# A change to a kernel

A Trainium2 kernel in raw Bass. Each change is traced through the code before it is run; then its result is given, and at the end why.

## The inputs

From the reference program:

~~~python
D_MODEL = 1024
BATCH = 1
SEQ = 256
DEPTH = 2
HYENA_WIDTH = D_MODEL // 2
HYENA_ORDER = 2
SHORT_CONV = 3
FILTER_EMB = 33
FILTER_HIDDEN = 64
HYENA_TARGET = 1e-2
FAST_DECAY_PCT = 0.3
SLOW_DECAY_PCT = 1.5
N_DIFF_HEADS = 4
DIFF_HEAD_DIM = 64
DIFF_V_DIM = 2 * DIFF_HEAD_DIM
QK_WIDTH = N_DIFF_HEADS * 2 * DIFF_HEAD_DIM
ATTN_WIDTH = N_DIFF_HEADS * DIFF_V_DIM
ROPE_THETA = 10000.0
Q_BLOCK = 128
N_BRANCHES = 2
IN_WIDTH = 3 * HYENA_WIDTH + 2 * QK_WIDTH + ATTN_WIDTH + N_BRANCHES * D_MODEL
D_FF = 2752
N_EXPERTS = 8
TOP_K = 2
MOE_BLOCK = 128
N_DENSE = (DEPTH + 1) // 2
N_MOE = DEPTH // 2
RMS_EPS = 1e-6
kernel_name = "hybrid_hyena_diffattn_moe_encoder"
F32 = jnp.float32
~~~

The reference program's inputs, by name, type and shape:

~~~text
x: float32 [1, 256, 1024]
norm_mix: float32 [2, 1024]
w_in: float32 [2, 1024, 5120]
conv_w: float32 [2, 3, 1536]
w_f1: float32 [2, 33, 64]
b_f1: float32 [2, 64]
freq1: float32 [2, 64]
w_f2: float32 [2, 64, 64]
b_f2: float32 [2, 64]
freq2: float32 [2, 64]
w_f3: float32 [2, 64, 2048]
hy_bias: float32 [2, 2, 512]
q_norm: float32 [2, 64]
k_norm: float32 [2, 64]
lam_q1: float32 [2, 64]
lam_k1: float32 [2, 64]
lam_q2: float32 [2, 64]
lam_k2: float32 [2, 64]
subln_g: float32 [2, 128]
w_hy_o: float32 [2, 512, 1024]
w_at_o: float32 [2, 512, 1024]
w_out: float32 [2, 1024, 1024]
norm_ffn: float32 [2, 1024]
w_dense_gate: float32 [1, 1024, 2752]
w_dense_up: float32 [1, 1024, 2752]
w_dense_down: float32 [1, 2752, 1024]
w_router: float32 [1, 1024, 8]
w_moe_gate: float32 [1, 8, 1024, 2752]
w_moe_up: float32 [1, 8, 1024, 2752]
w_moe_down: float32 [1, 8, 2752, 1024]
~~~

## The kernel

This version passes the check below. Parts that the changes do not touch are left out, as marked.

~~~python
from contextlib import ExitStack
import numpy as np
import concourse.bass as bass
from concourse import mybir
ALU = mybir.AluOpType
ACT = mybir.ActivationFunctionType
AX_X = mybir.AxisListType.X
F32 = mybir.dt.float32
F32R = mybir.dt.float32r
I32 = mybir.dt.int32
P = 128
D = 1024
T = 256
TB = T // P
DEPTH = 2
HW = D // 2
KD = D // P
NH, DH, DV = 4, 64, 128
FE, FH = 33, 64
FF = 2752
NE, TOPK = 8, 2
EPS = 1e-6
SLAB = 2048
RAW_SLOTS, SPLIT_SLOTS = 6, 3
CHUNK = 256
NCH = FF // CHUNK
TAIL = FF - NCH * CHUNK
MIX_SLABS = 28
FFN_SLABS = 36
CAP = 96
XTRA = (T * TOPK) // (CAP + 1)
NBLK = NE + XTRA
SLOT_ROWS = -(-(NBLK + 2) * CAP // P) * P
FIRST = {("mix", 0): 0, ("ffn", 0): MIX_SLABS, ("mix", 1): MIX_SLABS + FFN_SLABS,
         ("ffn", 1): 2 * MIX_SLABS + FFN_SLABS}
STAGES = [("mix", 0), ("ffn", 0), ("mix", 1), ("ffn", 1)]
LENGTH = {"mix": MIX_SLABS, "ffn": FFN_SLABS}
def raw_place(stage, p):
    return p + (RAW_SLOTS - MIX_SLABS % RAW_SLOTS if stage[0] == "mix" else 0)
def raw_slot(stage, p):
    return raw_place(stage, p) % RAW_SLOTS
def width_of(stage, p):
    return 4 * CHUNK if stage[0] == "ffn" and p < 4 else SLAB
FFN_WIDTHS = [4 * CHUNK] * 4 + [SLAB] * 27 + [8 * TAIL] * 2 + [SLAB, D]
SLAB_AT = [P * sum(FFN_WIDTHS[:p]) for p in range(FFN_SLABS)] + [3 * FF * D]
def uses_before(stage):
    total = [0] * RAW_SLOTS
    for s in STAGES[:STAGES.index(stage)]:
        for p in range(LENGTH[s[0]]):
            total[raw_slot(s, p)] += 1
    return total
def raw_value(stage, p):
    before = sum(raw_slot(stage, q) == raw_slot(stage, p) for q in range(p))
    return 16 * (uses_before(stage)[raw_slot(stage, p)] + before + 1)
def back(stage, p):
    every = [(s, q) for s in STAGES[:3] + [("ffn", 1)] for q in range(LENGTH[s[0]])]
    n = every.index((stage, p))
    return next((b for b in range(1, n + 1) if raw_slot(*every[n - b]) == raw_slot(stage, p)), None)
CHUNKS = ["v", "x1", "q", "x2", "k", "av", "g0", "g1", "g2", "g3"]
COLUMN = {"x1": 0, "x2": 512, "v": 1024, "q": 1536, "k": 2048, "av": 2560,
          "g0": 3072, "g1": 3584, "g2": 4096, "g3": 4608}
PLAN = [("hf0", [0, 1, 2, 3]), ("ht", [4, 5, 6, 7]), ("ft0", [0, 1, 2, 3]),
# ... lines 63 to 71 left out
PLAN_MOE = [("rt", [0, 1]), ("pos", [1])]
NEXT_HIDDEN = {"mT": ("n1", [4]), "wo1": ("n2", [6])}
def plan(layer):
    steps = [("f1", [0]), ("f2", [1])] if layer == 0 else []
    for step in PLAN:
        if layer + 1 < DEPTH and step[0] in NEXT_HIDDEN:
            steps.append(NEXT_HIDDEN[step[0]])
        steps.append(step)
    return steps + (PLAN_MOE if layer == 1 else [])
BANKS = dict(plan(0) + plan(1))
LAST_SLAB = {}
# ... lines 83 to 85 left out
def turns(counted):
    count, out = [0] * 8, {}
    for layer in range(DEPTH):
        for step, banks in plan(layer):
            for b in banks:
                count[b] += int(counted(step))
                out[layer, step, b] = count[b]
    return out
FILLS = turns(lambda step: step not in LAST_SLAB)
DRAINS = turns(lambda step: 1)
ROUND = 12582912.0
TWO_PI = (6.28125, 0.0019350051879882812, 3.019916050561733e-07)
PI_BELOW = 3.1415925
Q_FIRST = [0, NCH + 1]
LAMBDA_INIT = [0.8 - 0.6 * float(np.exp(-0.3 * layer)) for layer in range(DEPTH)]
PAR_CONV, PAR_GM, PAR_GF, PAR_QN, PAR_KN, PAR_SUB = 0, 36, 44, 52, 116, 180
PAR_N = PAR_SUB + DV
MOEC_TRI, MOEC_ONES, MOEC_TRIL, MOEC_E, MOEC_BASE, MOEC_BACK = 0, P, 2 * P, 2 * P + 64, 2 * P + 72, 2 * P + 80
MOEC_IOTA = 2 * P + 88
MOEC_N = MOEC_IOTA + CAP
def trunk(nc, x_in, slabs, par_d, lamv_d, wf1_d, wf2_d, bf_d, wf3_d, hyb_d, nffn_d, wr_d,
          cst_d, dft_d, decay_d, zt_d, moec_d, slot_h, slot_y, out):
    ctx = ExitStack()
    def sb(name, shape, dt=F32):
        return ctx.enter_context(nc.sbuf_tensor(name, shape, dt))
    def region(name, floats, variants):
        found = {}
        for variant in variants:
            inner = ExitStack()
            for n, shape, dt in variant:
                found[n] = inner.enter_context(nc.sbuf_tensor(n, shape, dt))
            assert sum(int(np.prod(s[1:])) for _, s, _ in variant) <= floats, name
            inner.close()
        sb(name, [P, floats])
        return found
    semaphores = {}
    def sem(name):
        if name not in semaphores:
            semaphores[name] = ctx.enter_context(nc.semaphore(name))
        return semaphores[name]
    RAW = sb("raw", [P, RAW_SLOTS, SLAB])
    HI = sb("w_hi", [P, SPLIT_SLOTS, SLAB], F32R)
    LO = sb("w_lo", [P, SPLIT_SLOTS, SLAB], F32R)
    X = sb("x", [P, TB, D])
    HTH = sb("hT_hi", [P, KD, T], F32R)
    HTL = sb("hT_lo", [P, KD, T], F32R)
    TMP = sb("tmp", [P, 1024])
    IDENT = sb("ident", [P, P])
    ROPE = sb("rope", [P, 2, TB, 32])
    PAR = sb("par", [P, PAR_N])
    STAT = sb("stat", [P, 96])
    LAM = sb("lam", [P, 8])
    HALF = sb("minus_half", [P, 16])
    DIAG = TMP[:, 256:512].rearrange("p (t q) -> p t q", t=TB)
    SQUARES = sb("squares", [P, DV])
    R = {}
# ... lines 142 to 169 left out
    FSP = sb("filters", [P, 2, 2, 2, 512])
    HG = FSP[:, 0].rearrange("p a b c -> p a (b c)")
    DFT = sb("dft", [P, 2, 2, TB, P])
    X_SQUARED, UPAD, QT, KT = R["x_squared"], R["upad"], R["qT"], R["kT"]
    CONV, YS = R["conv"], R["ys"]
    XV, QKV, GATES = R["xv"], R["qkv"], R["gates"]
    PS = [ctx.enter_context(nc.psum_tensor(f"bank{b}", [P, 512], F32)) for b in range(8)]
# ... lines 177 to 181 left out
    turned, act_hi_ready, act_lo_ready = sem("act_turned"), sem("act_hi_ready"), sem("act_lo_ready")
    tok_loaded, tok_turned = sem("tok_loaded"), sem("tok_turned")
    g_hi_ready, g_lo_ready = sem("g_hi_ready"), sem("g_lo_ready")
    y_taken, y_free = sem("y_taken"), sem("y_free")
    class Steps:
        def __init__(self, eng, name):
            self.eng, self.own, self.count, self.last = eng, sem(name), 0, None
        def do(self, ins, signal=None, value=None):
            if signal is None:
                self.count += 1
                signal, value = self.own, self.count
            ins.then_inc(signal, 1)
            self.last = (signal, value)
        def settle(self):
            if self.last is not None:
                self.eng.wait_ge(*self.last)
    def event(name, layer):
        return sem(f"{name}_{layer}")
    def wait_filled(eng, layer, step, i):
        b = BANKS[step][i]
        if step in LAST_SLAB:
            eng.wait_ge(slab_used, FIRST["mix", layer] + LAST_SLAB[step] + 1)
        else:
            eng.wait_ge(filled[b], FILLS[layer, step, b])
    def bank(step, i):
        return PS[BANKS[step][i]]
    def gate_up_banks(layer):
        return (lambda tb, parity: PS[2 * parity + tb]) if layer == 0 else (lambda tb, parity: PS[parity])
    def turn_bank(layer, parity):
        return PS[2 * parity] if layer == 0 else PS[2]
    def drain_of(layer, step, i):
        b = BANKS[step][i]
        return drained[b], DRAINS[layer, step, b]
    def wait_drained(eng, layer, step, i):
        eng.wait_ge(*drain_of(layer, step, i))
    S_MAX, S_NEG, S_SUM, S_FAC = (STAT[:, 64 + 4 * i:68 + 4 * i] for i in range(4))
    def router(dve, v, tt, ts, stt):
        vec = nc.vector
        lg, cmp, cmp2, rank = R["lg"], R["cmp"], R["cmp2"], R["rank"]
        sel1, sel2, sel, tv, place, far = (R[k] for k in ("sel1", "sel2", "sel", "tv", "place", "far"))
        cnt, over, jump, nbf, chosen = (R[k] for k in ("cnt", "over", "jump", "nbf", "chosen"))
        tril = R["moec"][:, MOEC_TRIL:MOEC_TRIL + 64].rearrange("p (a b) -> p a b", a=NE)
        base, back_row = (R["moec"][:, at:at + NE] for at in (MOEC_BASE, MOEC_BACK))
        iota = R["moec"][:, MOEC_IOTA:MOEC_IOTA + CAP]
        def flat(ap):
            return ap.rearrange("p a b -> p (a b)")
        def per_token(ap):
            return ap.unsqueeze(1).broadcast_to([P, TB, NE])
        def reduce(dst, src, signal=None, value=None):
            v.do(vec.tensor_reduce(dst, src, AX_X, ALU.add), signal, value)
        v.do(vec.memset(nbf[:, :], 0.0))
        for tb in range(TB):
            wait_filled(dve, 1, "rt", tb)
            reduce(lg[:, tb, :], bank("rt", tb)[:, 0:2 * NE].rearrange("p (a e) -> p e a", a=2), *drain_of(1, "rt", tb))
        for tb in range(TB):
# ... lines 237 to 239 left out
        tt(cmp[:, :, :, :], other, own, ALU.is_gt)
        tt(cmp2[:, :, :, :], other, own, ALU.is_equal)
        v.settle()
        for tb in range(TB):
# ... lines 244 to 248 left out
        v.settle()
        ts(sel1[:, :, :], rank[:, :, :], 0.0, None, ALU.is_equal)
        ts(sel2[:, :, :], rank[:, :, :], 1.0, None, ALU.is_equal)
        v.settle()
        tt(sel[:, :, :], sel1[:, :, :], sel2[:, :, :], ALU.add, sem("sel_ready"), 1)
        tt(cmp[:, :, 0, :], sel1[:, :, :], lg[:, :, :], ALU.mult)
        tt(cmp[:, :, 1, :], sel2[:, :, :], lg[:, :, :], ALU.mult)
        v.settle()
        reduce(tv[:, 0, :], cmp[:, :, 0, :])
        reduce(tv[:, 1, :], cmp[:, :, 1, :])
        v.settle()
        tt(tv[:, 2, :], tv[:, 1, :], tv[:, 0, :], ALU.subtract)
        v.settle()
        tt(tv[:, 2, :], tv[:, 2, :], STAT[:, 4:4 + TB], ALU.mult, sem("top_diff"), 1)
        for tb in range(TB):
            stt(HG[:, tb, :], X[:, tb, :], STAT[:, 4 + tb:5 + tb], R["g_row"][:, :], ALU.mult, ALU.mult,
                sem("h_scaled"), tb + 1)
        wait_filled(dve, 1, "pos", 0)
        counted = bank("pos", 0)[:, 0:TB * NE].rearrange("p (t e) -> p t e", t=TB)
        stt(R["place0"][:, :], counted[:, :, 0], 1.0, sel[:, :, 0].bitcast(F32), ALU.add, ALU.mult)
        total = bank("pos", 0)[:, TB * NE:(TB + 1) * NE]
        ts(over[:, :], total, float(CAP), None, ALU.is_gt)
        v.settle()
        for tb in range(TB):
            ts(R["psel"][:, tb, :], iota, R["place0"][:, tb:tb + 1], None, ALU.is_equal, None, sem("psel_ready"), tb + 1)
        stt(over[:, :], total, float(2 * CAP), over[:, :], ALU.is_gt, ALU.add, *drain_of(1, "pos", 0))
        v.settle()
        reduce(nbf[:, 0:1], over[:, :])
        tt(place[:, :, :], counted, per_token(base), ALU.add)
        ts(far[:, :, :], counted, float(CAP), None, ALU.is_ge)
        v.settle()
        ts(nbf[:, 0:1], nbf[:, 0:1], float(NE), None, ALU.add)
        tt(cmp[:, 0, :, :], over[:, :].unsqueeze(1).broadcast_to([P, NE, NE]), tril, ALU.mult)
        v.settle()
        v.do(vec.tensor_copy(R["nbi"][:, :], nbf[:, :]), sem("blocks_known"), 1)
        reduce(cnt[:, :], cmp[:, 0, :, :])
        v.settle()
        stt(jump[:, :], cnt[:, :], float(CAP), back_row, ALU.mult, ALU.add)
        v.settle()
        tt(far[:, :, :], far[:, :, :], per_token(jump[:, :]), ALU.mult)
# ... lines 289 to 295 left out
        v.settle()
        v.do(vec.tensor_copy(R["rowi"][:, :, :], R["rowf"][:, :, :]), sem("rows_known"), 1)
    def router_rest(dve, v, tt, ts, stt):
        vec = nc.vector
        tv, cnt, over, oh, prod, nbf = (R[k] for k in ("tv", "cnt", "over", "oh", "prod", "nbf"))
        erow = R["moec"][:, MOEC_E:MOEC_E + NE]
        tt(R["end"][:, :], cnt[:, :], over[:, :], ALU.add)
        v.settle()
        for j in range(XTRA):
            ts(R["within"][:, j, :], R["end"][:, :], float(j), None, ALU.is_gt)
        v.settle()
        for j in range(XTRA):
            stt(oh[:, j, :], cnt[:, :], float(j), R["within"][:, j, :], ALU.is_le, ALU.mult)
        v.settle()
        tt(prod[:, 0:XTRA, :], oh[:, 0:XTRA, :], erow.unsqueeze(1).broadcast_to([P, XTRA, NE]), ALU.mult)
        v.settle()
        v.do(vec.tensor_reduce(nbf[:, NE:NBLK], prod[:, 0:XTRA, :], AX_X, ALU.add))
        v.settle()
        v.do(vec.tensor_copy(R["nbe"][:, :], nbf[:, :]), sem("experts_known"), 1)
        dve.wait_ge(sem("top_exp"), 1)
        ts(tv[:, 4, :], tv[:, 3, :], 1.0, None, ALU.add)
        v.settle()
        v.do(vec.reciprocal(tv[:, 5, :], tv[:, 4, :]))
        v.settle()
        tt(tv[:, 6, :], tv[:, 3, :], tv[:, 5, :], ALU.mult)
    def load_hidden(eng, layer):
        for dst, src in ((R["zT"][:, :], zt_d), (R["wf1"][:, :], wf1_d[layer]), (R["bf"][:, :], bf_d[layer]),
                         (R["wf2"][:, :], wf2_d[layer])):
            eng.dma_start(dst, src).then_inc(event("hidden_loaded", layer), 16)
    def load_parameters(eng, layer):
        for dst, src in ((R["lamv"][:, :, :].rearrange("p a b -> p (a b)"),
                          lamv_d[layer:layer + 1, :].to_broadcast([P, 4 * DH])),
                         (R["wf3"][:, :], wf3_d[layer]),
                         (R["decay"][:, :, :, :].rearrange("p a b c -> p (a b c)"), decay_d),
                         (R["hyb"][:, :], hyb_d[layer:layer + 1, :]),
                         (PAR[:, :], par_d[layer])):
            eng.dma_start(dst, src).then_inc(event("par_loaded", layer), 16)
    block = ctx.enter_context(nc.Block())
    @block.sync
    def _(sp):
        def put(slot, dst, src, free):
            if free is not None:
                sp.wait_ge(lo_ready, free)
            sp.dma_start(dst, src).then_inc(raw_loaded[slot], 16)
# ... lines 340 to 346 left out
        for layer in range(DEPTH):
# ... lines 348 to 355 left out
            def slab(e, p, n, at, width, rows=P):
                slot = p % RAW_SLOTS
                put(slot, RAW[0:rows, slot, 0:width],
                    blocks[e, at].rearrange("o (p n) -> p (o n)", p=rows), n - RAW_SLOTS + 1)
            def block_slabs(n0, e, b=None):
                for p in range(4):
                    slab(e, p, n0 + p, slice(p * P * 4 * CHUNK, (p + 1) * P * 4 * CHUNK), 4 * CHUNK)
                with sp.Fori(0, 4) as i:
                    for j in range(6):
                        at = sp.snap(SLAB_AT[4 + j] + 6 * P * SLAB * i)
                        slab(e, 4 + j, sp.snap(n0 + 6 * i) + 4 + j, bass.ds(at, P * SLAB), SLAB)
                if b is not None:
                    sp.wait_ge(sem("slots_filled"), 16 * TOPK * TB)
                    sp.wait_ge(tok_turned, 2 * b + 2)
                    sp.dma_start(R["tok"][0:CAP, :], slot_h[bass.ds(sp.snap(CAP * b + 2 * CAP), CAP), :])\
                        .then_inc(tok_loaded, 16)
                    sp.wait_ge(y_taken, 2 * b + 2)
                    sp.dma_start(slot_y[bass.ds(sp.snap(CAP * b), CAP), :], R["y"][0:CAP, :]).then_inc(y_free, 16)
                for p in range(28, FFN_SLABS):
                    rows = TAIL - P if p == FFN_SLABS - 1 else P
                    slab(e, p, n0 + p, slice(SLAB_AT[p], SLAB_AT[p + 1]), (SLAB_AT[p + 1] - SLAB_AT[p]) // rows, rows)
            if layer == 0:
                block_slabs(first, slice(0, 1))
# ... lines 379 to 390 left out
        sp.wait_ge(y_taken, 2 * nb + 2)
        sp.dma_start(slot_y[bass.ds(sp.snap(CAP * nb), CAP), :], R["y"][0:CAP, :]).then_inc(sem("last_y_stored"), 16)
        out_rows = out.rearrange("(p t) d -> p t d", t=TB)
        for tb in range(TB):
# ... lines 395 to 398 left out
    def _(pool):
        g = Steps(pool, "pool_steps")
        def rstd(layer, name, src, dst, n, width):
            pool.wait_ge(event(f"{name}_ss", layer), 1)
            if width == D:
                g.do(nc.gpsimd.tensor_tensor(dst, src, STAT[:, TB:2 * TB], ALU.add))
                g.settle()
                src = dst
            g.do(nc.gpsimd.tensor_scalar(dst, src, 1.0 / width, EPS, ALU.mult, ALU.add))
            g.settle()
            s = event(f"{name}_rstd", layer)
            g.do(nc.gpsimd.tensor_tensor(dst, dst, HALF[:, 0:n], ALU.pow), s, 1)
        g.do(nc.gpsimd.memset(HALF[:, :], -0.5))
        g.settle()
        for layer in range(DEPTH):
# ... lines 414 to 429 left out
            if layer == 1:
                wait_filled(pool, layer, "yaT", 1)
                pool.dma_start(R["g_row"][:, :], nffn_d.to_broadcast([P, D])).then_inc(sem("moe_loaded"), 16)
                pool.dma_start(R["wr"][:, :, :], wr_d.rearrange("(k p) e -> p k e", p=P)).then_inc(sem("moe_loaded"), 16)
                pool.dma_start(R["moec"][:, :], moec_d).then_inc(sem("moe_loaded"), 16)
# ... lines 435 to 437 left out
        pool.wait_ge(y_free, 32)
        pool.wait_ge(sem("h_scaled"), TB)
        pool.wait_ge(sem("rows_known"), 1)
        for k in range(TOPK):
# ... lines 442 to 445 left out
        for tb in range(TB):
# ... lines 447 to 451 left out
    def _(act):
        a = Steps(act, "act_steps")
        done = [0]
        def copy(dst, src, signal=None, value=None, **kw):
            a.do(nc.scalar.activation(dst, src, ACT.Copy, **kw), signal, value)
        def split(n, slot_value, raw_slot, split_slot, width=SLAB):
            act.wait_ge(raw_loaded[raw_slot], slot_value)
            if not isinstance(n, int) or n >= SPLIT_SLOTS:
                act.wait_ge(slab_used, n - (SPLIT_SLOTS - 1))
            nc.scalar.activation(HI[:, split_slot, 0:width], RAW[:, raw_slot, 0:width], ACT.Copy)\
              .then_inc(hi_ready, 1)
        def split_to(last, stage):
            first = FIRST[stage]
            while done[0] <= min(last, first + LENGTH[stage[0]] - 1):
                n = done[0]
                p = n - first
                split(n, raw_value(stage, p), raw_slot(stage, p), n % SPLIT_SLOTS, width_of(stage, p))
                done[0] += 1
        for layer in range(DEPTH):
            stage = ("mix", layer)
            first = FIRST[stage]
            def ahead(step):
                split_to(first + LAST_SLAB[step] + 2, stage)
            def evac(step, i, dst, src=None, **kw):
                wait_filled(act, layer, step, i)
                copy(dst, bank(step, i)[:, :] if src is None else src, *drain_of(layer, step, i), **kw)
            def squares(i, name):
                tb, half = i // 2, i % 2
                cols = slice(half * 512, (half + 1) * 512)
                a.do(nc.scalar.activation(X_SQUARED[:, tb, cols], X[:, tb, cols], ACT.Square,
                                          accum_out=STAT[:, TB * half + tb:TB * half + tb + 1]),
                     *((event(f"{name}_ss", layer), 1) if i == 3 else (None, None)))
            def sine(which, j):
                act.wait_ge(event("sin_arg", which), j + 1)
                a.do(nc.scalar.activation(R["hdn"][:, j, :], R["rnd"][:, :], ACT.Sin),
                     event("sin_done", which), j + 1)
# ... lines 488 to 580 left out
            def turned_h(i):
                wait_filled(act, layer, "fht", i)
                for j in range(2):
                    kd = 2 * i + j
                    copy(HTH[:, kd, :], bank("fht", i)[:, j * T:(j + 1) * T], event("fht_hi", layer), kd + 1,
                         scale=PAR[:, PAR_GF + kd:PAR_GF + kd + 1])
# ... lines 587 to 610 left out
            def ffn_split(p, n0, r0, width=SLAB):
                split(n0 + p, 16 * (uses[p % RAW_SLOTS] + p // RAW_SLOTS + 1) + r0, p % RAW_SLOTS,
                      (first + p) % SPLIT_SLOTS, width)
            tbs, rows = (TB, P) if layer == 0 else (1, CAP)
            gate_up_bank = gate_up_banks(layer)
            def silu(q, n, parity, width=CHUNK):
                act.wait_ge(slab_used, n + 1)
                if not isinstance(q, int) or q:
                    act.wait_ge(act_done, q)
                for tb in range(tbs):
                    src = gate_up_bank(tb, parity)[0:rows, 0:width]
                    scale = STAT[:, 4 + tb:5 + tb] if layer == 0 else 1.0
                    ins = nc.scalar.activation(R["silu"][0:rows, tb, 0:width], src, ACT.Silu, scale=scale)
                ins.then_inc(silu_done, 1)
            def turned_hi(q, parity):
                act.wait_ge(turned, q + 1)
                nc.scalar.activation(R["act_hi"][:, :, 0:tbs * rows], turn_bank(layer, parity)[:, 0:2 * tbs * rows].rearrange("p (k t) -> p k t", k=2),
                                     ACT.Copy).then_inc(act_hi_ready, 1)
            def clear(table):
                act.dma_start(table.rearrange("(b p) d -> p b d", p=P),
                              X_SQUARED[:, 0, :].unsqueeze(1).broadcast_to([P, SLOT_ROWS // P, D])).then_inc(y_free, 16)
            def turned_tokens_hi(b):
                for i in range(2):
                    act.wait_ge(tok_turned, 2 * b + i + 1)
                    nc.scalar.activation(HTH[:, 4 * i:4 * i + 4, 0:CAP],
                                         PS[6 + i][:, 0:4 * CAP].rearrange("p (k t) -> p k t", k=4), ACT.Copy)\
                        .then_inc(g_hi_ready, 1)
            def take_y(b):
                act.wait_ge(slab_used, FFN_SLABS * b + first)
                act.wait_ge(y_free, 16 * b + 32)
                nc.scalar.activation(R["y"][0:CAP, 0:512], PS[4][0:CAP, :], ACT.Copy).then_inc(y_taken, 1)
            def ffn_block(b, is_moe):
                n0 = act.snap(FFN_SLABS * b + first) if is_moe else first
                r0 = act.snap(16 * (FFN_SLABS // RAW_SLOTS) * b) if is_moe else 0
                qb = act.snap((NCH + 1) * b + Q_FIRST[layer]) if is_moe else Q_FIRST[layer]
                if is_moe:
                    ffn_split(2, n0, r0, 4 * CHUNK)
                ffn_split(3, n0, r0, 4 * CHUNK)
                if is_moe:
                    take_y(b)
                ffn_split(4, n0, r0)
                ffn_split(5, n0, r0)
                silu(qb, n0 + 3, 0)
                ffn_split(6, n0, r0)
                def chunk(p, q, parity, n0, r0, width=SLAB):
                    turned_hi(q - 1, 1 - parity)
                    ffn_split(p + 3, n0, r0, width)
                    silu(q, n0 + p + 1, parity)
                    ffn_split(p + 4, n0, r0, width)
                    ffn_split(p + 5, n0, r0, width)
                if not is_moe:
                    act.wait_ge(sem("zeros_ready"), 1)
                    clear(slot_h)
                with act.Fori(0, 4) as i:
                    n0i, r0i = act.snap(n0 + 6 * i), act.snap(r0 + 16 * i)
                    qi = act.snap(qb + 2 * i)
                    chunk(4, qi + 1, 1, n0i, r0i)
                    chunk(7, qi + 2, 0, n0i, r0i)
                if not is_moe:
                    clear(slot_y)
                turned_hi(qb + NCH - 2, 0)
                ffn_split(31, n0, r0, 8 * TAIL)
                silu(qb + NCH - 1, n0 + 29, 1)
                ffn_split(32, n0, r0, 8 * TAIL)
                ffn_split(33, n0, r0)
                turned_hi(qb + NCH - 1, 1)
                ffn_split(34, n0, r0, D)
                silu(qb + NCH, n0 + 32, 0, TAIL)
                ffn_split(35, n0, r0, D)
                turned_hi(qb + NCH, 0)
                if is_moe:
                    ffn_split(FFN_SLABS, n0, r0, 4 * CHUNK)
                    turned_tokens_hi(b + 1)
                    ffn_split(FFN_SLABS + 1, n0, r0, 4 * CHUNK)
            if layer == 0:
                act.wait_ge(event("norm_ffn_rstd", 0), 1)
                ffn_block(0, False)
                done[0] = FIRST["mix", 1]
            else:
                turned_tokens_hi(0)
                act.wait_ge(sem("blocks_known"), 1)
                nb = act.value_load(R["nbi"][0:1, 0:1], min_val=NE, max_val=NBLK)
                with act.Fori(0, nb) as b:
                    ffn_block(b, True)
                take_y(nb)
    @block.vector
    def _(dve):
        v = Steps(dve, "dve_steps")
        vec = nc.vector
        done = [0]
        def tt(dst, in0, in1, op, signal=None, value=None):
            v.do(vec.tensor_tensor(dst, in0, in1, op), signal, value)
        def ts(dst, in0, s1, s2, op0, op1=None, signal=None, value=None):
            v.do(vec.tensor_scalar(dst, in0, s1, s2, op0, *([op1] if op1 else [])), signal, value)
        def stt(dst, in0, s, in1, op0, op1, signal=None, value=None):
            v.do(vec.scalar_tensor_tensor(out=dst, in0=in0, scalar=s, in1=in1, op0=op0, op1=op1), signal, value)
        def split(n, raw_slot, split_slot, width=SLAB):
            dve.wait_ge(hi_ready, n + 1)
            vec.tensor_tensor(LO[:, split_slot, 0:width], RAW[:, raw_slot, 0:width],
                              HI[:, split_slot, 0:width].bitcast(F32), ALU.subtract).then_inc(lo_ready, 1)
        def split_to(last, stage):
            first = FIRST[stage]
            while done[0] <= min(last, first + LENGTH[stage[0]] - 1):
                n = done[0]
                split(n, raw_slot(stage, n - first), n % SPLIT_SLOTS, width_of(stage, n - first))
                done[0] += 1
        def flat(ap):
            return ap.rearrange("p a b -> p (a b)")
        for layer in range(DEPTH):
            stage = ("mix", layer)
            first = FIRST[stage]
            def sine_arg(which, step, j):
                dve.wait_ge(event("hidden_loaded", which), 4 * 16)
                wait_filled(dve, layer, step, 0)
                arg, rnd = R["arg"][:, :], R["rnd"][:, :]
                ts(arg, bank(step, 0)[0:FH, 0:T], R["bf"][:, 2 * j:2 * j + 1], R["bf"][:, 2 * j + 1:2 * j + 2],
                   ALU.add, ALU.mult, *drain_of(layer, step, 0))
                v.settle()
                ts(rnd, arg, float(np.float32(0.5 / np.pi)), ROUND, ALU.mult, ALU.add)
                v.settle()
                ts(rnd, rnd, ROUND, None, ALU.subtract)
                for part in TWO_PI:
                    v.settle()
                    stt(arg, rnd, -part, arg, ALU.mult, ALU.add)
                v.settle()
                ts(rnd, arg, PI_BELOW, -PI_BELOW, ALU.min, ALU.max, event("sin_arg", which), j + 1)
# ... lines 737 to 747 left out
            def diagonal(name, ready):
                dve.wait_ge(event(f"{name}_rstd", layer), 1)
                for tb in range(TB):
                    ts(DIAG[:, tb, :], IDENT[:, :], STAT[:, 4 + tb:5 + tb], None, ALU.mult, None,
                       event(ready, layer), tb + 1)
# ... lines 753 to 756 left out
            def turned_h(i):
                dve.wait_ge(event("fht_hi", layer), 2 * i + 2)
                for j in range(2):
                    kd = 2 * i + j
                    stt(HTL[:, kd, :], bank("fht", i)[:, j * T:(j + 1) * T], PAR[:, PAR_GF + kd:PAR_GF + kd + 1],
                        HTH[:, kd, :].bitcast(F32), ALU.mult, ALU.subtract,
                        *(drain_of(layer, "fht", i) if j else (None, None)))
# ... lines 764 to 792 left out
            def butterflies(step, low, high):
                for ri in range(2):
                    wait_drained(dve, layer, step, 2 * ri + 1)
                    even = bank(step, 2 * ri)[:, :]
                    tt(low[:, ri, :], even, high[:, ri, :], ALU.add)
                    v.settle()
                    tt(high[:, ri, :], *((high[:, ri, :], even) if ri else (even, high[:, ri, :])), ALU.subtract,
                       *drain_of(layer, step, 2 * ri))
            t0, t1 = TMP[:, 0:512], TMP[:, 512:1024]
            def multiply_spectra(o, kt):
                re, im = YS[:, kt, 0, :], YS[:, kt, 1, :]
                v.settle()
                tt(t0, FSP[:, kt, o, 1, :], im, ALU.mult)
                tt(t1, FSP[:, kt, o, 1, :], re, ALU.mult)
                v.settle()
                tt(re, FSP[:, kt, o, 0, :], re, ALU.mult)
                tt(im, FSP[:, kt, o, 0, :], im, ALU.mult)
                v.settle()
                tt(re, re, t0, ALU.subtract)
                tt(im, im, t1, ALU.add)
            def even_odd_spectra(o):
                v.settle()
                tt(t0, YS[:, 0, 0, :], YS[:, 1, 0, :], ALU.subtract)
                tt(t1, YS[:, 0, 1, :], YS[:, 1, 1, :], ALU.subtract)
                v.settle()
                tt(YS[:, 0, 0, :], YS[:, 0, 0, :], YS[:, 1, 0, :], ALU.add)
                tt(YS[:, 0, 1, :], YS[:, 0, 1, :], YS[:, 1, 1, :], ALU.add, event("ys_ready", layer), o + 1)
            for step, _ in PLAN:
# ... lines 821 to 961 left out
                elif step[:2] == "wo":
                    if step == "wo1":
                        turned_h(0)
                        turned_h(1)
                        if layer == 1:
                            dve.wait_ge(sem("wr_hi_ready"), 1)
                            tt(R["wr_parts"][:, :, 1, :], R["wr"][:, :, :], R["wr_parts"][:, :, 0, :].bitcast(F32), ALU.subtract,
                               sem("wr_lo_ready"), 1)
                        split_to(FIRST["ffn", layer] + 1, ("ffn", layer))
# ... lines 971 to 982 left out
            if layer == 1:
                dve.wait_ge(sem("moe_loaded"), 48)
            tbs, rows = (TB, P) if layer == 0 else (1, CAP)
            gate_up_bank = gate_up_banks(layer)
            def mult(q, parity, width=CHUNK):
                dve.wait_ge(silu_done, q + 1)
                for tb in range(tbs):
                    up = gate_up_bank(tb, parity)[0:rows, width:2 * width]
                    silu, to = R["silu"][0:rows, tb, 0:width], R["act"][0:rows, tb, 0:width]
                    if layer == 0:
                        ins = vec.scalar_tensor_tensor(out=to, in0=up, scalar=STAT[:, 4 + tb:5 + tb], in1=silu,
                                                       op0=ALU.mult, op1=ALU.mult)
                    else:
                        ins = vec.tensor_tensor(to, silu, up, ALU.mult)
                ins.then_inc(act_done, 1)
            def turned_lo(q, parity):
                dve.wait_ge(act_hi_ready, q + 1)
                vec.tensor_tensor(R["act_lo"][:, :, 0:tbs * rows],
                                  turn_bank(layer, parity)[:, 0:2 * tbs * rows].rearrange("p (k t) -> p k t", k=2),
                                  R["act_hi"][:, :, 0:tbs * rows].bitcast(F32), ALU.subtract).then_inc(act_lo_ready, 1)
            def turned_tokens_lo(b):
                for i in range(2):
                    dve.wait_ge(g_hi_ready, 2 * b + i + 1)
                    vec.tensor_tensor(HTL[:, 4 * i:4 * i + 4, 0:CAP],
                                      PS[6 + i][:, 0:4 * CAP].rearrange("p (k t) -> p k t", k=4),
                                      HTH[:, 4 * i:4 * i + 4, 0:CAP].bitcast(F32), ALU.subtract).then_inc(g_lo_ready, 1)
            def take_y(b):
                dve.wait_ge(slab_used, FFN_SLABS * b + first)
                dve.wait_ge(y_free, 16 * b + 32)
                vec.tensor_copy(R["y"][0:CAP, 512:1024], PS[5][0:CAP, :]).then_inc(y_taken, 1)
            def ffn_split(p, n0, width=SLAB):
                split(n0 + p, p % FFN_SLABS % RAW_SLOTS, (first + p) % SPLIT_SLOTS, width)
            def ffn_block(b, is_moe):
                n0 = dve.snap(FFN_SLABS * b + first) if is_moe else first
                qb = dve.snap((NCH + 1) * b + Q_FIRST[layer]) if is_moe else Q_FIRST[layer]
                if is_moe:
                    ffn_split(2, n0, 4 * CHUNK)
                ffn_split(3, n0, 4 * CHUNK)
                if is_moe:
                    take_y(b)
                ffn_split(4, n0)
                mult(qb, 0)
                ffn_split(5, n0)
                ffn_split(6, n0)
                def chunk(p, q, parity, n0):
                    turned_lo(q - 1, 1 - parity)
                    ffn_split(p + 3, n0)
                    mult(q, parity)
                    ffn_split(p + 4, n0)
                    ffn_split(p + 5, n0)
                with dve.Fori(0, 4) as i:
                    n0i, qi = dve.snap(n0 + 6 * i), dve.snap(qb + 2 * i)
                    chunk(4, qi + 1, 1, n0i)
                    chunk(7, qi + 2, 0, n0i)
                turned_lo(qb + NCH - 2, 0)
                ffn_split(31, n0, 8 * TAIL)
                mult(qb + NCH - 1, 1)
                ffn_split(32, n0, 8 * TAIL)
                ffn_split(33, n0)
                turned_lo(qb + NCH - 1, 1)
                ffn_split(34, n0, D)
                mult(qb + NCH, 0, TAIL)
                ffn_split(35, n0, D)
                turned_lo(qb + NCH, 0)
                if is_moe:
                    ffn_split(FFN_SLABS, n0, 4 * CHUNK)
                    turned_tokens_lo(b + 1)
                    ffn_split(FFN_SLABS + 1, n0, 4 * CHUNK)
            if layer == 0:
                ffn_block(0, False)
                dve.wait_ge(slab_used, first + FFN_SLABS)
                for i in range(4):
                    tb, half = i // 2, slice((i % 2) * 512, (i % 2) * 512 + 512)
                    tt(X[:, tb, half], X[:, tb, half], PS[4 + i][:, :], ALU.add,
                       event("ffn_added", 0), i + 1)
                done[0] = FIRST["mix", 1]
            else:
                router(dve, v, tt, ts, stt)
                turned_tokens_lo(0)
                router_rest(dve, v, tt, ts, stt)
                nb = dve.value_load(R["nbi"][0:1, 0:1], min_val=NE, max_val=NBLK)
                with dve.Fori(0, nb) as b:
                    ffn_block(b, True)
                take_y(nb)
                for tb in range(TB):
                    for k in range(TOPK):
                        dve.wait_ge(sem(f"got{k}_{tb}"), 16)
                        v.settle()
                        stt(X[:, tb, :], R["got"][:, k, tb, :], R["tv"][:, 5 + k, tb:tb + 1], X[:, tb, :],
                            ALU.mult, ALU.add, *((sem("combined"), tb + 1) if k else (None, None)))
    @block.tensor
    def _(pe):
        mm = nc.tensor.matmul
        def hi_terms(out_, left, right, start):
            mm(out_, left[0], right[0], start=start, stop=False)
            mm(out_, left[1], right[1], start=False, stop=False)
        def bank_free(layer, step, i):
            b = BANKS[step][i]
            if DRAINS[layer, step, b] > 1:
                pe.wait_ge(drained[b], DRAINS[layer, step, b] - 1)
        def fill(layer, step, i, ins):
            ins.then_inc(filled[BANKS[step][i]], 1)
        def turn(dst, src):
            return nc.tensor.transpose(dst, src, IDENT[:, :])
        def w_parts(n_mod, lo, hi):
            return HI[:, n_mod, lo:hi], LO[:, n_mod, lo:hi]
        def project(layer, step, n, k0, nk, start, stop, turned_w, turned_by=None):
            s = n % SPLIT_SLOTS
            pe.wait_ge(hi_ready, n + 1)
            for k in range(nk):
# ... lines 1093 to 1095 left out
                if turned_w:
                    for m in range(4):
                        w_hi, _ = w_parts(s, k * 512 + m * P, k * 512 + (m + 1) * P)
                        hi_terms(bank(step, m)[:, 0:T], (w_hi, w_hi), (HTH[:, kd, :], HTL[:, kd, :]), start and k == 0)
                else:
                    w_hi, _ = w_parts(s, k * 512, (k + 1) * 512)
                    for tb in range(TB):
                        tok = slice(tb * P, (tb + 1) * P)
                        hi_terms(bank(step, tb)[:, :], (HTH[:, kd, tok], HTL[:, kd, tok]), (w_hi, w_hi), start and k == 0)
            pe.wait_ge(lo_ready, n + 1)
            for k in range(nk):
# ... lines 1107 to 1118 left out
        def hold_clock(n):
            for _ in range(n):
                mm(PS[4][:, 0:2 * P], DFT[:, 0, 0, 0, :], DFT[:, 0, 1, :, :].rearrange("p a b -> p (a b)"), start=True, stop=True)
        def turn_h(layer, i):
            for tb in range(TB):
                wait_drained(pe, layer, f"wo{i // 2}", tb)
            bank_free(layer, "fht", i)
            for j in range(4):
                kd, tb = 2 * i + j // 2, j % 2
                ins = turn(bank("fht", i)[:, j * P:(j + 1) * P], X[:, tb, kd * P:(kd + 1) * P])
            fill(layer, "fht", i, ins)
        for layer in range(DEPTH):
# ... lines 1131 to 1290 left out
            def gate_up(n, s, k0, nk, width, q, parity, turned_by=None):
                pe.wait_ge(hi_ready, n + 1)
                for k in range(nk):
# ... lines 1294 to 1297 left out
                    for tb in range(tbs):
                        tok = slice(tb * rows, (tb + 1) * rows)
                        hi_terms(gate_up_bank(tb, parity)[0:rows, 0:2 * width],
                                 (HTH[:, kd, tok], HTL[:, kd, tok]), (w_hi, w_hi), kd == 0)
                pe.wait_ge(lo_ready, n + 1)
                for k in range(nk):
                    kd = k0 + k
                    _, w_lo = w_parts(s, k * 2 * width, (k + 1) * 2 * width)
                    for tb in range(tbs):
                        tok = slice(tb * rows, (tb + 1) * rows)
                        ins = mm(gate_up_bank(tb, parity)[0:rows, 0:2 * width], HTH[:, kd, tok], w_lo,
                                 start=False, stop=kd == KD - 1)
                ins.then_inc(slab_used, 1)
            def turn_act(q, parity, width=CHUNK):
                pe.wait_ge(act_done, q + 1)
                for k in range(2):
                    h = min(P, width - k * P)
                    for tb in range(tbs):
                        at = (k * tbs + tb) * rows
                        ins = nc.tensor.transpose(turn_bank(layer, parity)[0:h, at:at + rows], R["act"][0:rows, tb, k * P:k * P + h],
                                                  IDENT[0:rows, 0:rows])
                ins.then_inc(turned, 1)
            def down(n, s, q, start, stop=False, tiles=((0, P), (1, P))):
                def term(left, right, first=False, last=False):
                    for j, (k, h) in enumerate(tiles):
                        for tb in range(tbs):
                            tok = slice(tb * rows, (tb + 1) * rows)
                            for half in range(2):
                                at = j * D + half * 512
                                ins = mm(PS[4 + 2 * tb + half][0:rows, :], left[0:h, k, tok], right[0:h, s, at:at + 512],
                                         start=first and k == 0, stop=last and k == 1)
                    return ins
                pe.wait_ge(hi_ready, n + 1)
                pe.wait_ge(act_hi_ready, q + 1)
                term(R["act_hi"], HI, first=start)
                pe.wait_ge(act_lo_ready, q + 1)
                term(R["act_lo"], HI)
                pe.wait_ge(lo_ready, n + 1)
                term(R["act_hi"], LO, last=stop).then_inc(slab_used, 1)
            def pick_tokens():
                pe.wait_ge(sem("psel_ready"), TB)
                pe.wait_ge(sem("h_scaled"), TB)
                for i in range(2):
                    for k in range(4):
                        kd = 4 * i + k
                        for tb in range(TB):
                            ins = mm(PS[6 + i][:, k * CAP:(k + 1) * CAP], HG[:, tb, kd * P:(kd + 1) * P],
                                     R["psel"][:, tb, :], start=tb == 0, stop=tb == TB - 1)
                    ins.then_inc(tok_turned, 1)
            def turn_tokens(b):
                pe.wait_ge(tok_loaded, 16 * b + 16)
                for i in range(2):
                    for k in range(4):
                        kd = 4 * i + k
                        ins = nc.tensor.transpose(PS[6 + i][:, k * CAP:(k + 1) * CAP],
                                                  R["tok"][0:CAP, kd * P:(kd + 1) * P], IDENT[0:CAP, 0:CAP])
                    ins.then_inc(tok_turned, 1)
            def ffn_block(b, is_moe):
                n0 = pe.snap(FFN_SLABS * b + first) if is_moe else first
                qb = pe.snap((NCH + 1) * b + Q_FIRST[layer]) if is_moe else Q_FIRST[layer]
                def slot(p):
                    return (first + p) % SPLIT_SLOTS
                if is_moe:
                    pe.wait_ge(g_lo_ready, 2 * b + 2)
                for part in range(4):
                    gate_up(n0 + part, slot(part), 2 * part, 2, CHUNK, qb, 0, None if is_moe else "fht")
                    if part == 0 and not is_moe:
                        turn_h(0, 2)
                        turn_h(0, 3)
                def pair(n0, qb, start):
                    for j in range(2):
                        p, q = 4 + 3 * j, qb + 1 + j
                        gate_up(n0 + p, slot(p), 0, 4, CHUNK, q, 1 - j)
                        if is_moe and start and j == 0:
                            pe.wait_ge(y_taken, 2 * b + 2)
                        turn_act(q - 1, j)
                        gate_up(n0 + p + 1, slot(p + 1), 4, 4, CHUNK, q, 1 - j)
                        down(n0 + p + 2, slot(p + 2), q - 1, start and j == 0)
                pair(n0, qb, True)
                with pe.Fori(1, 4) as i:
                    pair(pe.snap(n0 + 6 * i), pe.snap(qb + 2 * i), False)
                q = qb + NCH - 1
                gate_up(n0 + 28, slot(28), 0, 4, CHUNK, q, 1)
                turn_act(q - 1, 0)
                gate_up(n0 + 29, slot(29), 4, 4, CHUNK, q, 1)
                down(n0 + 30, slot(30), q - 1, False)
                gate_up(n0 + 31, slot(31), 0, 4, TAIL, q + 1, 0)
                turn_act(q, 1)
                gate_up(n0 + 32, slot(32), 4, 4, TAIL, q + 1, 0)
                down(n0 + 33, slot(33), q, False)
                turn_act(q + 1, 0, TAIL)
                if is_moe:
                    turn_tokens(b)
                down(n0 + 34, slot(34), q + 1, False, tiles=((0, P),))
                down(n0 + 35, slot(35), q + 1, False, True, tiles=((1, TAIL - P),))
# ... lines 1393 to 1419 left out
    both = np.stack([decay, decay])
    both[1, 0] = 0
    both = both.reshape(2, P, TB, HW).transpose(1, 2, 0, 3).reshape(P, 4 * HW)
# ... lines 1423 to 1432 left out
def mixer_slabs(w_in, w_hy, w_at, w_out):
    found = []
    for c in CHUNKS:
        for k in (0, 4):
            found.append(w_in[k * P:(k + 4) * P, COLUMN[c]:COLUMN[c] + 512])
    for w in (w_hy, w_at):
        for h in range(2):
            found.append(w[:, h * 512:(h + 1) * 512])
    for h in range(2):
        for k in (0, 4):
            found.append(w_out[k * P:(k + 4) * P, h * 512:(h + 1) * 512])
    return np.stack([f.reshape(4, P, 512).transpose(1, 0, 2).reshape(P, SLAB) for f in found])
def ffn_slabs(gate, up, down):
    def gate_up(k0, nk, col):
        both = np.stack([w[k0 * P:(k0 + nk) * P, col].reshape(nk, P, -1) for w in (gate, up)], axis=2)
        return both.transpose(1, 0, 2, 3).ravel()
    def rows(c):
        return down[c * CHUNK:(c + 1) * CHUNK].reshape(2, P, D).transpose(1, 0, 2).ravel()
    found = [gate_up(2 * part, 2, slice(0, CHUNK)) for part in range(4)]
    for c in range(1, NCH + 1):
        col = slice(c * CHUNK, min((c + 1) * CHUNK, FF))
        found += [gate_up(0, 4, col), gate_up(4, 4, col), rows(c - 1)]
    return np.concatenate(found + [down[NCH * CHUNK:].ravel()])
def kernel(**inputs):
# ... lines 1457 to 1467 left out
    ins = dict(
        x=a["x"][0], par=par,
        lamv=np.concatenate([a["lam_q1"], a["lam_k1"], a["lam_q2"], a["lam_k2"]], axis=1),
        wf1=a["w_f1"], wf2=a["w_f2"],
        bf=np.stack([a["b_f1"], a["freq1"], a["b_f2"], a["freq2"]], axis=2),
        wf3=a["w_f3"], hyb=a["hy_bias"].reshape(DEPTH, 2 * HW), nffn=a["norm_ffn"][1:2], wr=a["w_router"][0],
# ... lines 1474 to 1482 left out
    for name, value in ins.items():
        value = np.ascontiguousarray(value)
        arrays[f"in_{name}"] = value
        aps[name] = nc.dram_tensor(f"in_{name}", value.shape, mybir.dt.from_np(value.dtype), kind="ExternalInput").ap()
    out = nc.dram_tensor("out_x", (T, D), F32, kind="ExternalOutput").ap()
    slot_h, slot_y = (nc.dram_tensor(name, (SLOT_ROWS, D), F32, kind="Internal").ap() for name in ("slot_h", "slot_y"))
# ... lines 1489 to 1494 left out
~~~

## The check

Each version is built for the chip and then run in the instruction-level simulator with its race detector on. The run must end, and the outputs must be finite and agree with the reference within bounds. A version can fail by a data race, a semaphore race, a deadlock, NaN or inf, wrong values, a read of memory that it has not written, or a refusal by the build. The simulator fills memory that was never written with NaN and refuses most reads of bytes that still belong to an earlier tile.

## Change 1, to the kernel above

~~~diff
--- before.py
+++ after.py
@@ -209,6 +209,8 @@
         return (lambda tb, parity: PS[2 * parity + tb]) if layer == 0 else (lambda tb, parity: PS[parity])
     def turn_bank(layer, parity):
         return PS[2 * parity] if layer == 0 else PS[2]
+    def picked_to(kd):
+        return PS[(6, 7, 2, 3)[kd // 2]][:, kd % 2 * CAP:(kd % 2 + 1) * CAP]
     def drain_of(layer, step, i):
         b = BANKS[step][i]
         return drained[b], DRAINS[layer, step, b]
@@ -260,9 +262,6 @@
         tt(tv[:, 2, :], tv[:, 1, :], tv[:, 0, :], ALU.subtract)
         v.settle()
         tt(tv[:, 2, :], tv[:, 2, :], STAT[:, 4:4 + TB], ALU.mult, sem("top_diff"), 1)
-        for tb in range(TB):
-            stt(HG[:, tb, :], X[:, tb, :], STAT[:, 4 + tb:5 + tb], R["g_row"][:, :], ALU.mult, ALU.mult,
-                sem("h_scaled"), tb + 1)
         wait_filled(dve, 1, "pos", 0)
         counted = bank("pos", 0)[:, 0:TB * NE].rearrange("p (t e) -> p t e", t=TB)
         stt(R["place0"][:, :], counted[:, :, 0], 1.0, sel[:, :, 0].bitcast(F32), ALU.add, ALU.mult)
@@ -270,7 +269,8 @@
         ts(over[:, :], total, float(CAP), None, ALU.is_gt)
         v.settle()
         for tb in range(TB):
-            ts(R["psel"][:, tb, :], iota, R["place0"][:, tb:tb + 1], None, ALU.is_equal, None, sem("psel_ready"), tb + 1)
+            ts(R["psel"][:, tb, :], iota, R["place0"][:, tb:tb + 1], STAT[:, 4 + tb:5 + tb], ALU.is_equal, ALU.mult,
+               sem("psel_ready"), tb + 1)
         stt(over[:, :], total, float(2 * CAP), over[:, :], ALU.is_gt, ALU.add, *drain_of(1, "pos", 0))
         v.settle()
         reduce(nbf[:, 0:1], over[:, :])
@@ -366,7 +366,7 @@
                         slab(e, 4 + j, sp.snap(n0 + 6 * i) + 4 + j, bass.ds(at, P * SLAB), SLAB)
                 if b is not None:
                     sp.wait_ge(sem("slots_filled"), 16 * TOPK * TB)
-                    sp.wait_ge(tok_turned, 2 * b + 2)
+                    sp.wait_ge(g_lo_ready, 2 * b + 2)
                     sp.dma_start(R["tok"][0:CAP, :], slot_h[bass.ds(sp.snap(CAP * b + 2 * CAP), CAP), :])\
                         .then_inc(tok_loaded, 16)
                     sp.wait_ge(y_taken, 2 * b + 2)
@@ -629,9 +629,15 @@
             def clear(table):
                 act.dma_start(table.rearrange("(b p) d -> p b d", p=P),
                               X_SQUARED[:, 0, :].unsqueeze(1).broadcast_to([P, SLOT_ROWS // P, D])).then_inc(y_free, 16)
+            def picked_hi():
+                for kd in range(KD):
+                    if kd % 2 == 0:
+                        act.wait_ge(sem("picked"), kd // 2 + 1)
+                    nc.scalar.activation(HTH[:, kd, 0:CAP], picked_to(kd), ACT.Copy,
+                                         scale=PAR[:, PAR_GF + kd:PAR_GF + kd + 1]).then_inc(sem("picked_hi"), 1)
             def turned_tokens_hi(b):
                 for i in range(2):
-                    act.wait_ge(tok_turned, 2 * b + i + 1)
+                    act.wait_ge(tok_turned, 2 * b + i - 1)
                     nc.scalar.activation(HTH[:, 4 * i:4 * i + 4, 0:CAP],
                                          PS[6 + i][:, 0:4 * CAP].rearrange("p (k t) -> p k t", k=4), ACT.Copy)\
                         .then_inc(g_hi_ready, 1)
@@ -687,7 +693,7 @@
                 ffn_block(0, False)
                 done[0] = FIRST["mix", 1]
             else:
-                turned_tokens_hi(0)
+                picked_hi()
                 act.wait_ge(sem("blocks_known"), 1)
                 nb = act.value_load(R["nbi"][0:1, 0:1], min_val=NE, max_val=NBLK)
                 with act.Fori(0, nb) as b:
@@ -1000,9 +1006,20 @@
                 vec.tensor_tensor(R["act_lo"][:, :, 0:tbs * rows],
                                   turn_bank(layer, parity)[:, 0:2 * tbs * rows].rearrange("p (k t) -> p k t", k=2),
                                   R["act_hi"][:, :, 0:tbs * rows].bitcast(F32), ALU.subtract).then_inc(act_lo_ready, 1)
+            def scale_rows(tb):
+                stt(HG[:, tb, :], X[:, tb, :], STAT[:, 4 + tb:5 + tb], R["g_row"][:, :], ALU.mult, ALU.mult,
+                    sem("h_scaled"), tb + 1)
+            def picked_lo():
+                for kd in range(KD):
+                    dve.wait_ge(sem("picked_hi"), kd // 2 * 2 + 2)
+                    ins = vec.scalar_tensor_tensor(out=HTL[:, kd, 0:CAP], in0=picked_to(kd),
+                                                   scalar=PAR[:, PAR_GF + kd:PAR_GF + kd + 1],
+                                                   in1=HTH[:, kd, 0:CAP].bitcast(F32), op0=ALU.mult, op1=ALU.subtract)
+                    if kd % 4 == 3:
+                        ins.then_inc(g_lo_ready, 1)
             def turned_tokens_lo(b):
                 for i in range(2):
-                    dve.wait_ge(g_hi_ready, 2 * b + i + 1)
+                    dve.wait_ge(g_hi_ready, 2 * b + i - 1)
                     vec.tensor_tensor(HTL[:, 4 * i:4 * i + 4, 0:CAP],
                                       PS[6 + i][:, 0:4 * CAP].rearrange("p (k t) -> p k t", k=4),
                                       HTH[:, 4 * i:4 * i + 4, 0:CAP].bitcast(F32), ALU.subtract).then_inc(g_lo_ready, 1)
@@ -1058,7 +1075,9 @@
                 done[0] = FIRST["mix", 1]
             else:
                 router(dve, v, tt, ts, stt)
-                turned_tokens_lo(0)
+                scale_rows(0)
+                picked_lo()
+                scale_rows(1)
                 router_rest(dve, v, tt, ts, stt)
                 nb = dve.value_load(R["nbi"][0:1, 0:1], min_val=NE, max_val=NBLK)
                 with dve.Fori(0, nb) as b:
@@ -1336,14 +1355,11 @@
                 term(R["act_hi"], LO, last=stop).then_inc(slab_used, 1)
             def pick_tokens():
                 pe.wait_ge(sem("psel_ready"), TB)
-                pe.wait_ge(sem("h_scaled"), TB)
-                for i in range(2):
-                    for k in range(4):
-                        kd = 4 * i + k
-                        for tb in range(TB):
-                            ins = mm(PS[6 + i][:, k * CAP:(k + 1) * CAP], HG[:, tb, kd * P:(kd + 1) * P],
-                                     R["psel"][:, tb, :], start=tb == 0, stop=tb == TB - 1)
-                    ins.then_inc(tok_turned, 1)
+                for kd in range(KD):
+                    for tb in range(TB):
+                        ins = mm(picked_to(kd), X[:, tb, kd * P:(kd + 1) * P], R["psel"][:, tb, :], start=tb == 0, stop=tb == TB - 1)
+                    if kd % 2:
+                        ins.then_inc(sem("picked"), 1)
             def turn_tokens(b):
                 pe.wait_ge(tok_loaded, 16 * b + 16)
                 for i in range(2):
~~~

### Trace

1. The hunks, in order.
 - `picked_to(kd)`: a new view of banks 6, 7, 2, 3, two blocks of 96 columns per bank.
 - `router`: the two `stt` into `HG` (signal `h_scaled`) leave; `psel` gets a second pointer scalar `STAT[:, 4+tb]` and op `mult`.
 - SP: the wait before the `tok` load becomes `g_lo_ready >= 2*b + 2`.
 - ACT: `picked_hi` is new (semaphore `picked_hi`); `turned_tokens_hi` waits for a value 2 lower and is replaced at the start by `picked_hi()`.
 - DVE: `scale_rows` and `picked_lo` are new; `turned_tokens_lo` waits for a value 2 lower; the call order is `scale_rows(0)`, `picked_lo`, `scale_rows(1)`.
 - PE: `pick_tokens` multiplies `X` by `psel`, signals `picked` and drops the `h_scaled` wait.

2. `picked_to`. kd 0,1 give bank 6 columns 0:96 and 96:192; kd 4,5 give bank 2; kd 6,7 give bank 3. 192 fp32 is 768 bytes, inside one 2 KiB bank. With `start=tb == 0`, kd 1 clears the bank's bits only after kd 0 has both of its terms, so no open sum is lost; the Trainium skill's PSUM page says `first_mm` clears bits and not data.

3. Are banks 2 and 3 free when PE writes them? PE first waits for `psel_ready >= 2`. DVE issues `psel` after `turned_h`, whose stt drains the "fht" banks, after the X updates, and after waiting for "rt" and "pos", which are banks 0 and 1 (`PLAN_MOE`). Earlier mixer banks feed X, hence DVE, before this point. The later owner of bank 2 is `turn_bank` for layer 1, `PS[2]`: its first write is in `turn_act`, behind `pe.wait_ge(g_lo_ready, 2 * b + 2)`, which at b=0 means that all eight `picked_lo` reads are done. Banks 2 and 3 are covered at both ends.

4. Could two engines meet in a bank? ACT at kd 0 waits for `picked >= 1`, which PE raises after kd 1; at kd 4 for 3; at kd 6 for 4, raised after kd 7. PE has then left that bank. DVE at kd 0 waits for `picked_hi >= 0+2`, at kd 5 for `2*2+2 = 6`, at kd 7 for 8: ACT has finished both blocks of the bank. Each bank goes PE, ACT, DVE in turn.

5. Counts. `tok_turned` now comes only from `turn_tokens`, 2 per block. At the end of block 0, `turned_tokens_hi(1)` waits for 2+0-1=1, then 2; in block 3, `turned_tokens_hi(4)` waits for 7 and 8, exactly the total after four calls. `g_hi_ready` starts at 0 since `picked_hi` has its own semaphore; `turned_tokens_lo(1)` waits for 1 and 2. `g_lo_ready` gets 2 from `picked_lo` (kd 3 and 7), then 2 per block, so PE's 2, 4, 6 are unchanged. Each of these semaphores has one incrementing engine.

6. Does SP still protect `tok`? At block b the load must follow `turn_tokens(b-1)`. `g_lo_ready >= 2b+2` needs `turned_tokens_lo(b)`, which needs ACT's `turned_tokens_hi(b)`, which needs `tok_turned >= 2b`. For b=0 it needs the picks' evacuation. The new wait is stronger than the old one. Could it hang? DVE makes that increment at the end of block b-1 after split `FFN_SLABS`, which is slab 0 of block b; SP has queued slabs 0 to 27 of block b first. There is no cycle. After the last block no further load waits.

7. Values. Old: X * rstd * `g_row`, picked by 0/1. New: `psel` is (iota == place0) * rstd per token partition, the matmul contracts tokens, and gamma comes from `PAR[:, PAR_GF + kd]` per feature partition. `turned_h` uses the same PAR column on the same kd layout in layer 1, and PAR is not reloaded after layer 1. Layer 1 `silu` uses scale 1.0, so rstd enters once. The low part `in0 * PAR - HTH` repeats the `turned_h` form.

8. Operand legality. `tensor_scalar` with two [P,1] scalars needs one dtype for both; `STAT` is F32 and `place0` was already used as a comparison scalar. Its declaration is left out. `X` and `HG` (a view of `filters`) are both F32, so the matmul's pairing with `psel` is unchanged in type. `activation` Copy with a PAR scale already occurs in `turned_h`. `scalar_tensor_tensor` has one PSUM tensor, and both SBUF operands start at partition 0.

9. STAT and X before their first read. `STAT[:, 4:4+TB]` is read by the `top_diff` tt ahead of `psel` on DVE, so its readiness is no newer demand. PE reads X directly now: `turn_h` already waits for the "wo" drains, and DVE's psel follows all of those writes. The next writer of X is the final combine, behind `got` loads that follow every block. `v.settle()` before `psel` covers `place0`.

10. HTH and HTL. The old contents are read by the "rt" matmuls, earlier on PE than the picks; matmuls complete in program order by the skill's TensorE page, so `picked` implies that those reads are over.

11. `HG` is now written later. Pool waits for `h_scaled >= TB` and `rows_known` before scattering; `scale_rows` gives 1 and 2, in order. The removed PE wait covered only HG, which PE no longer reads. Can DVE stall before `scale_rows(1)`? `picked_lo` needs ACT and PE, which need `psel_ready`, set inside `router`. `scale_rows(1)` comes before the loop, so `slots_filled` is reachable.

12. Is `g_row` overwritten early? `scale_rows(1)` reads it after `blocks_known`, while ACT may already run `take_y(0)`, which writes `R["y"][0:CAP, 0:512]`. Later ACT writes (`silu`) need `slab_used` for part 3, hence DVE's lo split of slab 2, after `scale_rows(1)`. The `tok` load needs `slots_filled`, after `h_scaled`. Only `y` against `g_row` remains: the region declarations are left out. `router_rest` reads `moec` and `tv` in that same window already, so MoE constants had to be apart from `y`; for `g_row` itself the printed lines do not decide.

13. `router_rest` reads `cnt` and `over`, both settled inside `router`; the interposed stt touch neither. Its first settle now covers later work too.

14. Weighing: counts, banks, values and waits all close on printed lines. The riskiest new access is PE's write of banks 2 and 3, closed by `psel_ready` before and `g_lo_ready` after. The one remaining doubt is the placement of `g_row` against `y`. The forecast is a pass.

Verdict before the run: it passes the check (chance of passing: 83 in 100).

### Result

The version passed the check.

## Why change 1 passed

A near version failed with a data race:

~~~text
PsumBankConflict: PSUM bank conflict (core 0): Activation READ(bank6) and the earlier PE WRITE(bank6) both use PSUM bank 6, partitions 0-31, and nothing orders them: the earlier instruction is PE instruction #2893 and engine Activation is only synchronized with PE instructions through #2889.
Prior Instruction I-6353 :  PE Matmult out=[dt.float32@bank6_set+288:[[512, 128], [1, 96]]] in=[dt.float32@psel_set+96:[[192, 128], [1, 96]], dt.float32@x_set+1408:[[2048, 128], [1, 128]]] start_tensor_calc=False stop_tensor_calc=True tile_size=(128, 128) tile_position=(0, 0)  update:S[picked]++1
[cut]
~~~

From that version to this one:

~~~diff
--- before.py
+++ after.py
@@ -210,4 +210,6 @@
     def turn_bank(layer, parity):
         return PS[2 * parity] if layer == 0 else PS[2]
+    def picked_to(kd):
+        return PS[(6, 7, 2, 3)[kd // 2]][:, kd % 2 * CAP:(kd % 2 + 1) * CAP]
     def drain_of(layer, step, i):
         b = BANKS[step][i]
@@ -632,5 +634,5 @@
                     if kd % 2 == 0:
                         act.wait_ge(sem("picked"), kd // 2 + 1)
-                    nc.scalar.activation(HTH[:, kd, 0:CAP], PS[6 + kd // 4][:, kd % 4 * CAP:(kd % 4 + 1) * CAP], ACT.Copy,
+                    nc.scalar.activation(HTH[:, kd, 0:CAP], picked_to(kd), ACT.Copy,
                                          scale=PAR[:, PAR_GF + kd:PAR_GF + kd + 1]).then_inc(sem("picked_hi"), 1)
             def turned_tokens_hi(b):
@@ -1010,6 +1012,6 @@
             def picked_lo():
                 for kd in range(KD):
-                    dve.wait_ge(sem("picked_hi"), kd + 1)
-                    ins = vec.scalar_tensor_tensor(out=HTL[:, kd, 0:CAP], in0=PS[6 + kd // 4][:, kd % 4 * CAP:(kd % 4 + 1) * CAP],
+                    dve.wait_ge(sem("picked_hi"), kd // 2 * 2 + 2)
+                    ins = vec.scalar_tensor_tensor(out=HTL[:, kd, 0:CAP], in0=picked_to(kd),
                                                    scalar=PAR[:, PAR_GF + kd:PAR_GF + kd + 1],
                                                    in1=HTH[:, kd, 0:CAP].bitcast(F32), op0=ALU.mult, op1=ALU.subtract)
@@ -1356,6 +1358,5 @@
                 for kd in range(KD):
                     for tb in range(TB):
-                        ins = mm(PS[6 + kd // 4][:, kd % 4 * CAP:(kd % 4 + 1) * CAP], X[:, tb, kd * P:(kd + 1) * P],
-                                 R["psel"][:, tb, :], start=tb == 0, stop=tb == TB - 1)
+                        ins = mm(picked_to(kd), X[:, tb, kd * P:(kd + 1) * P], R["psel"][:, tb, :], start=tb == 0, stop=tb == TB - 1)
                     if kd % 2:
                         ins.then_inc(sem("picked"), 1)
~~~

The place most likely to break is a PSUM bank handed to ACT before PE has finished with it. `pick_tokens` raises `picked` after every odd `kd`, and `picked_hi` starts at `kd` 0 on `picked >= 1`. That is safe only if each bank holds exactly one such pair. `PS[(6, 7, 2, 3)[kd // 2]]` gives that: `kd` 0,1 in bank 6, then 7, 2 and 3.

The near version used `PS[6 + kd // 4]`, four blocks per bank, with the same signal. The message shows the result. The PE write at `bank6_set+288` is block 3 (3 × 96), and `x_set+1408` is 1024 + 384, so `kd` 3, `tb` 1, instruction #2893. Four matmuls earlier, #2889 is the last of `kd` 1, which is as far as ACT had waited. ACT was therefore reading bank 6 while `kd` 2 and 3 could still be written there.

The deciding rule is in the message and the Trainium skill's PSUM page: two engines on one bank and quadrant need an order, even at disjoint columns.

The DVE wait `kd // 2 * 2 + 2` does the same between ACT and DVE; the old `kd + 1` would have let DVE read one block while ACT read the next in the same bank. That failure was not run. Reuse of bank 2 is held back by `pe.wait_ge(g_lo_ready, 2 * b + 2)`.

On a chip. No chip run of this version is shown, and a pass in the simulator leaves that open.

The trace in hindsight. The forecast was right. Steps 2 to 4 decided it: two blocks per bank, and each bank passing from PE to ACT to DVE on whole-pair counts, the very order that the near version lacked. Step 3 rested partly on left-out lines, since the bank list in `PLAN` and the earlier drains are not all printed; step 10 on the unprinted "rt" matmuls; step 12 on the unprinted region declarations. The pass settles the open doubt of step 12 for this run: `take_y(0)` writing `R["y"]` did not collide with `scale_rows(1)` reading `g_row`.

To carry over. When a consumer is allowed to start after part of a producer's matmuls, check that each semaphore increment covers everything the producer will write in that PSUM bank and quadrant before it waits for the readers, not merely the columns to be read; check the same for the next reader on another engine.
